# A change to a kernel

A Trainium2 kernel in raw Bass for eight cores. Each change is traced through the code before it is run; then its result is given, and at the end why.

## The inputs

From the reference program:

~~~python
D_MODEL = 1024
BATCH = 8
SEQ = 4096
DEPTH = 1
HEAD_DIM = 64
A_HEADS = D_MODEL // (2 * HEAD_DIM)
A_KV_HEADS = max(1, A_HEADS // 4)
A_WINDOW = 128
B_HEADS = D_MODEL // (2 * HEAD_DIM)
B_PATTERNS = ((128, 1), (512, 4), (2048, 16))
BLOCK = 128
ROPE_THETA = 10000.0
EPS = 1e-6
NEG = -1e30
A_WIDTH = A_HEADS * HEAD_DIM
A_KV_WIDTH = A_KV_HEADS * HEAD_DIM
B_WIDTH = B_HEADS * HEAD_DIM
MIX_WIDTH = A_WIDTH + B_WIDTH
IN_SPLITS = (A_WIDTH, A_KV_WIDTH, A_KV_WIDTH, A_WIDTH, B_WIDTH, B_WIDTH, B_WIDTH, B_WIDTH)
IN_WIDTH = sum(IN_SPLITS)
def setup_inputs(seed: int = 0) -> dict:
    key = jax.random.key(seed)
    ks = jax.random.split(key, 10)
    f32 = jnp.float32
    x = jax.random.normal(ks[0], (BATCH, SEQ, D_MODEL), f32)
    norm_gain = 1.0 + 0.1 * jax.random.normal(ks[1], (DEPTH, D_MODEL), f32)
    w_in = jax.random.normal(ks[2], (DEPTH, D_MODEL, IN_WIDTH), f32) * D_MODEL ** -0.5
    q_norm_a = 1.0 + 0.1 * jax.random.normal(ks[3], (DEPTH, HEAD_DIM), f32)
    k_norm_a = 1.0 + 0.1 * jax.random.normal(ks[4], (DEPTH, HEAD_DIM), f32)
    sinks_a = 0.5 * jax.random.normal(ks[5], (DEPTH, A_HEADS), f32)
    q_norm_b = 1.0 + 0.1 * jax.random.normal(ks[6], (DEPTH, HEAD_DIM), f32)
    k_norm_b = 1.0 + 0.1 * jax.random.normal(ks[7], (DEPTH, HEAD_DIM), f32)
    w_out = jax.random.normal(ks[8], (DEPTH, MIX_WIDTH, D_MODEL), f32) * MIX_WIDTH ** -0.5
    return {"x": x, "norm_gain": norm_gain, "w_in": w_in,
            "q_norm_a": q_norm_a, "k_norm_a": k_norm_a, "sinks_a": sinks_a,
            "q_norm_b": q_norm_b, "k_norm_b": k_norm_b, "w_out": w_out}
~~~

## The kernel

This version passes the check below. Parts that the changes do not touch are left out, as marked.

~~~python
import math
import numpy as np
import ml_dtypes
import concourse.bass as bass
import concourse.mybir as mybir
from collections import namedtuple
from contextlib import ExitStack
from concourse.bass_utils import run_bass_kernel_spmd
F32 = mybir.dt.float32
BF16 = mybir.dt.bfloat16
AF = mybir.ActivationFunctionType
ALU = mybir.AluOpType
S = 4096
D = 1024
E_IN = 3328
NCORES = 8
EPS = 1e-6
TB = 512
NTB = S // TB
NR, NA, NJJ = 4, 4, 32
C_QA, C_KA, C_VA, C_GA, C_QB, C_KB, C_VB, C_GB = 0, 512, 640, 768, 1280, 1792, 2304, 2816
QA, QB, KB = ([(_c + 128 * _i, _g, _k, _t + _i) for _i in range(4)]
              for _c, _g, _k, _t in ((C_QA, 0, "q", 0), (C_QB, 2, "q", 4), (C_KB, 3, "k", 1)))
QK = [(C_KA, 1, "k", 0), QA[0], QA[1], KB[0], QA[2], QA[3], KB[1], QB[0], QB[1], KB[2], QB[2], KB[3], QB[3]]
NQK = len(QK)
GATE = [C_GA + 128 * i for i in range(4)] + [C_GB + 128 * i for i in range(4)]
WCOLS = [512, 0, 1792, 256, 1280, 2048, 1536, 2304, 2560, 768, 1024, 2816, 3072]
def wblock(col):
    return next(i for i, a in enumerate(WCOLS) if a <= col < a + 256)
V_AFTER = {2: 0, 5: 1, 8: 2, 12: 3}
GROUPS = []
for _n in range(NTB):
    for _i in range(NQK):
        GROUPS.append((_n, "qk", _i))
        if _n and _i in V_AFTER:
            GROUPS.append((_n, "vb", V_AFTER[_i]))
    if _n == 0:
# ... lines 38 to 40 left out
NG = len(GROUPS) // NTB
def build_nc():
    nc = bass.Bass("TRN2", target_bir_lowering=False)
    dt = lambda name, shape, dtype, kind: nc.dram_tensor(name, shape, dtype, kind=kind).ap()
    x = dt("x", [S, D], F32, "ExternalInput")
    w_in = dt("w_in", [D, E_IN], F32, "ExternalInput")
    w_out = dt("w_out", [D, D], F32, "ExternalInput")
    gain_b = dt("gain_b", [128, D], F32, "ExternalInput")
    gvec = dt("gvec", [128, 4], F32, "ExternalInput")
    sinks_rep = dt("sinks_rep", [128, 4], F32, "ExternalInput")
    cosT = dt("cosT", [128, S], F32, "ExternalInput")
    sinT = dt("sinT", [128, S], F32, "ExternalInput")
    masks = dt("masks", [NMASK, 128, 2, 512], BF16, "ExternalInput")
    bones = dt("bones", [128, 128], BF16, "ExternalInput")
    rmat = dt("rmat", [128, 128], BF16, "ExternalInput")
    ident = dt("ident", [128, 128], BF16, "ExternalInput")
    out = dt("out", [S, D], F32, "ExternalOutput")
    QTs = dt("QTs", [8, 128, S], BF16, "Internal")
    KTs = dt("KTs", [5, 128, S], BF16, "Internal")
    GTs = dt("GTs", [8, 128, S], BF16, "Internal")
    VAs = dt("VAs", [S, 128], BF16, "Internal")
    VBs = dt("VBs", [S, 4, 128], BF16, "Internal")
    MTs = dt("MTs", [8, 128, S // 2], BF16, "Internal")
    with ExitStack() as ctx:
        sem = lambda n: ctx.enter_context(nc.semaphore(n))
        sems = lambda n, k: [sem(f"{n}{i}") for i in range(k)]
        sb = lambda n, s, d: ctx.enter_context(nc.sbuf_tensor(n, s, d))
        early = dict(Qc0=sb("Qc0", [128, S // NWIN], BF16), Kc0=sb("Kc0", [128, S], BF16),
                     Gc0=sb("Gc0", [128, S // NWIN], BF16), V1_0=sb("V1_0", [128, 17, 128], BF16),
                     mask_a=sb("mask_a", [128, 2, 512], BF16), ones_sb=sb("ones_sb", [128, 64], BF16),
                     sinkb=sb("sinkb", [128, 4], F32))
        with ExitStack() as c1:
            PB = projection_buffers(nc, c1)
        AB = attention_buffers(nc, ctx, early)
        OB = output_buffers(nc, ctx)
        OB.update(st_ps=AB["st_ps"], ol_ps=AB["ol_ps"], wo16=AB["wo16"], acc=AB["acc"], mixw=AB["mixw"])
        d_wo = sem("d_wo")
        P = project(nc, sem, sems, dict(x=x, w_in=w_in, gain_b=gain_b, gvec=gvec, cosT=cosT, sinT=sinT, bones=bones,
                                        rmat=rmat, ident=ident, QTs=QTs, KTs=KTs, GTs=GTs, VAs=VAs, VBs=VBs), PB)
        A = attend(nc, sem, sems, dict(masks=masks, sinks_rep=sinks_rep, w_out=w_out, QTs=QTs, KTs=KTs, GTs=GTs,
                                       VAs=VAs, VBs=VBs, MTs=MTs), AB, P, d_wo)
        O = output(nc, sem, sems, dict(x=x, MTs=MTs, out=out), OB, A, d_wo)
        def tensor(e):
            P["tensor"](e)
            A["tensor"](e)
            O["tensor"](e)
        def scalar(e):
            P["scalar"](e)
            A["scalar"](e)
            O["scalar"](e)
        def vector(e):
            P["vector"](e)
            A["vector"](e)
            O["vector"](e)
        def gpsimd(e):
            P["gpsimd"](e)
            A["gpsimd"](e)
        def sync(e):
            P["sync"](e, lambda: A["sync"](e, True))
            A["sync"](e, False)
            O["sync"](e)
# ... lines 102 to 108 left out
NXT, NCH, NSO, NSG, NPJ, NKP = 4, 5, 6, 4, 4, 2
def projection_buffers(nc, c1):
    sb = lambda n, s, d: c1.enter_context(nc.sbuf_tensor(n, s, d))
    with ExitStack() as c0:
        tr_ps = [c0.enter_context(nc.psum_tensor(f"tr_ps{i}", [128, 8, 128], BF16)) for i in range(4)]
    ps = lambda n, s: c1.enter_context(nc.psum_tensor(n, s, F32))
    return dict(
        w16=sb("w16", [128, 8, E_IN], BF16), gainb=sb("gainb", [128, D], F32), gv=sb("gv", [128, 4], F32),
        bones_sb=sb("bones_sb", [128, 128], BF16), rmat_sb=sb("rmat_sb", [128, 128], BF16),
# ... lines 118 to 132 left out
        ms_ps=[ps(f"ms_ps{i}", [128, TB]) for i in range(2)], rot_ps=[ps(f"rot_ps{i}", [128, TB]) for i in range(2)])
def project(nc, sem, sems, T, B):
    w16, gainb, gv, bones_sb, rmat_sb, ident_sb = (B[n] for n in ("w16", "gainb", "gv", "bones_sb", "rmat_sb", "ident_sb"))
    xt, xs16, junk16, ss, rstd, xsT = (B[n] for n in ("xt", "xs16", "junk16", "ss", "rstd", "xsT"))
# ... lines 137 to 150 left out
    def chain(n, i):
        return n * NQK + i
# ... lines 153 to 155 left out
    def wait_o16_free(e, k):
        if k >= NSO:
            if is_q(k - NSO):
                e.wait_ge(d_o16[k % NSO], 16 * qs_of_slot(k - NSO))
            else:
                e.wait_ge(s_kp, ks_upto(k - NSO))
# ... lines 162 to 164 left out
        n, kind, i = GROUPS[g - NPJ]
# ... lines 166 to 173 left out
    def pj(g):
        return pj_ps[g % NPJ]
    def wait_xsT(e, n):
        if n == 0:
            e.wait_ge(s_x0, 4)
        else:
            e.wait_ge(d_xsT[n % 2], 64 * ((n + 1) // 2))
    def load_x_tile(e, k):
        xv = T["x"].rearrange("(n j a r) d -> n r a j d", j=NJJ, a=NA, r=NR)
        for a in range(NA):
            e.dma_start(out=xt[k % NXT][32 * a:32 * a + 32, :], in_=xv[k // 4][k % 4][a]).then_inc(d_xt[k % NXT], 16)
    def stored(e, n):
        for s in range(NSO):
            e.wait_ge(d_o16[s], 16 * sum(is_q(k) for k in range(s, n * NQK, NSO)))
        for s in range(NKP):
            e.wait_ge(d_kp[s], 16 * len(range(s, ks_upto(n * NQK - 1), NKP)))
        for s in range(NSG):
            e.wait_ge(d_g16[s], 16 * len(range(s, n * 8, NSG)))
        for s in range(2):
            e.wait_ge(d_vst[s], 16 * 2 * n)
        e.wait_ge(d_vast, 16 * n)
    def tensor(e):
        def project_fm(n, g, col):
            wait_pj_free(e, g)
            wait_xsT(e, n)
            if n == 0:
                e.wait_ge(d_w[wblock(col)], 16)
            for dc in range(8):
                i = e.matmul(pj(g)[:], lhsT=w16[:, dc, col:col + 128], rhs=xsT[n % 2][:, dc, :],
                             start=(dc == 0), stop=(dc == 7))
            i.then_inc(s_pj, 1)
        def norm_and_rotate(k):
            e.wait_ge(s_sq, k + 1)
            if k >= 2:
                e.wait_ge(s_lnv, k - 1)
            e.matmul(ms_ps[k % 2][:], lhsT=bones_sb[:], rhs=sq16[k % NCH][:], start=True, stop=True).then_inc(s_ms, 1)
            e.wait_ge(s_qc, k + 1)
            if k >= 2:
                e.wait_ge(s_tb, k - 1)
            e.matmul(rot_ps[k % 2][:], lhsT=rmat_sb[:], rhs=qc16[k % NCH][:], start=True, stop=True).then_inc(s_rot, 1)
        def project_vb(n, g, j):
            wait_pj_free(e, g)
            if n == 0:
                e.wait_ge(d_w[wblock(C_VB)], 16)
                e.wait_ge(d_w[wblock(C_VB + 256)], 16)
            for dc in range(8):
                i = e.matmul(pj(g)[:], lhsT=xsT[n % 2][:, dc, j * 128:(j + 1) * 128], rhs=w16[:, dc, C_VB:C_VB + 512],
                             start=(dc == 0), stop=(dc == 7))
            i.then_inc(s_pj, 1)
        def project_va(n, g):
            wait_pj_free(e, g)
            for j in range(4):
                for dc in range(8):
                    i = e.matmul(pj(g)[:, 128 * j:128 * j + 128], lhsT=xsT[n % 2][:, dc, j * 128:(j + 1) * 128],
                                 rhs=w16[:, dc, C_VA:C_VA + 128], start=(dc == 0), stop=(dc == 7))
            i.then_inc(s_pj, 1)
        e.wait_ge(d_ident, 16)
        for j in range(4):
            e.wait_ge(s_xs16, j + 1)
            for c in range(8):
                i = e.transpose(out=tr_ps[j][:, c, :], in_=xs16[j][:, c * 128:(c + 1) * 128], identity=ident_sb[:])
            i.then_inc(s_tr, 1)
        for g, (n, kind, i) in enumerate(GROUPS):
            if kind == "qk":
                project_fm(n, g, QK[i][0])
            elif kind == "vb":
                project_vb(n, g, i)
            elif kind == "va":
                project_va(n, g)
            else:
                project_fm(n, g, GATE[i])
            if g and GROUPS[g - 1][1] == "qk":
                norm_and_rotate(chain(n, GROUPS[g - 1][2]))
    def scalar(e):
        def squares(k):
            e.wait_ge(d_xt[k % NXT], 64 * (k // NXT + 1))
            if k >= 1:
                e.wait_ge(s_ss, k)
            e.activation(out=junk16[:], in_=xt[k % NXT][:], func=AF.Square, accum_out=ss[:, k:k + 1]).then_inc(s_ss, 1)
        def rms(k0, k1):
            e.wait_ge(s_ss, k1)
            e.activation(out=rstd[:, k0:k1], in_=ss[:, k0:k1], func=AF.Ln, scale=1.0 / D, bias=EPS).then_inc(s_ln, k1 - k0)
            e.wait_ge(s_ln, k1)
            e.activation(out=rstd[:, k0:k1], in_=rstd[:, k0:k1], func=AF.Exp, scale=-0.5).then_inc(s_rs, k1 - k0)
# ... lines 258 to 281 left out
        def gate(n, g, gi):
            s = gi % NSG
            e.wait_ge(s_pj, g + 1)
            if n * 8 + gi >= NSG:
                e.wait_ge(d_g16[s], 16 * ((n * 8 + gi) // NSG))
            e.activation(out=g16[s][:], in_=pj(g)[:], func=AF.Silu).then_inc(s_g16, 1)
        def store_gate(n, gi):
            s = gi % NSG
            e.wait_ge(s_g16, n * 8 + gi + 1)
            e.dma_start(out=T["GTs"][gi][:, n * TB:(n + 1) * TB], in_=g16[s][:]).then_inc(d_g16[s], 16)
        def keep_turned(j):
            e.wait_ge(s_tr, j + 1)
            e.activation(out=xsT[0][:, :, j * 128:(j + 1) * 128], in_=tr_ps[j][:], func=AF.Copy).then_inc(s_x0, 1)
# ... lines 295 to 303 left out
        for g, (n, kind, i) in enumerate(GROUPS):
# ... lines 305 to 364 left out
        def copy_va(n, g):
            e.wait_ge(s_pj, g + 1)
            if n >= 1:
                e.wait_ge(d_vast, 16 * n)
            e.tensor_copy(out=vast[:], in_=pj(g)[:].rearrange("p (j e) -> p j e", j=4)).then_inc(s_va, 1)
        def keep_turned(j):
            e.wait_ge(s_tr, j + 1)
            e.tensor_copy(out=xsT[0][:, :, j * 128:(j + 1) * 128], in_=tr_ps[j][:]).then_inc(s_x0, 1)
# ... lines 373 to 378 left out
        for g, (n, kind, i) in enumerate(GROUPS):
# ... lines 380 to 397 left out
    def gpsimd(e):
        w_view = T["w_in"].rearrange("(c p) e -> p c e", p=128)
        def add(k):
            cs = k % NCH
            e.wait_ge(s_ta, k + 1)
            e.wait_ge(s_tb, k + 1)
            if k >= NCH:
                e.wait_ge(s_o16, k - NCH + 1)
            e.tensor_tensor(out=tc[cs][:], in0=ta[cs][:], in1=tb[cs][:], op=ALU.add).then_inc(s_tc, 1)
        def to_token_order(k):
            x = ks_upto(k) - 1
            e.wait_ge(s_o16, k + 1)
            if x >= NKP:
                e.wait_ge(d_kp[x % NKP], 16 * (x // NKP))
            e.tensor_copy(out=kp16[x % NKP][:].rearrange("p (j a r) -> p r a j", a=NA, r=NR),
                          in_=o16[k % NSO][:].rearrange("p (r a j) -> p r a j", a=NA, r=NR)).then_inc(s_kp, 1)
        for b, c in enumerate(WCOLS):
            if b == 1:
                e.wait_ge(d_xt[1], 64)
            e.dma_start(out=w16[:, :, c:c + 256], in_=w_view[:, :, c:c + 256]).then_inc(d_w[b], 16)
        for k in range(NTB * NQK):
            add(k)
            i = k % NQK
            for x in range(k - 4, k + 1) if i == NQK - 1 else (k - 4,):
                if i >= 4 and not is_q(x):
                    to_token_order(x)
    def sync(e, load_first_pair):
        vbv = T["VBs"].rearrange("(n j a r) m e -> n r a j m e", j=NJJ, a=NA, r=NR)
        vav = T["VAs"].rearrange("(n j a r) e -> n a j r e", j=NJJ, a=NA, r=NR)
        def load_x(k):
            if k >= NXT:
                e.wait_ge(s_xs16, k - NXT + 1)
            load_x_tile(e, k)
        def load_tables(n):
            if n >= 2:
                e.wait_ge(s_tb, (n - 1) * NQK)
            e.dma_start(out=cosb[n % 2][:], in_=T["cosT"][:, n * TB:(n + 1) * TB]).then_inc(d_cs[n % 2], 16)
            e.dma_start(out=sinb[n % 2][:], in_=T["sinT"][:, n * TB:(n + 1) * TB]).then_inc(d_cs[n % 2], 16)
        def store_qk(n, i):
            k = chain(n, i)
            cols = slice(n * TB, (n + 1) * TB)
            if is_q(k):
                e.wait_ge(s_o16, k + 1)
                e.dma_start(out=T["QTs"][QK[i][3]][:, cols], in_=o16[k % NSO][:]).then_inc(d_o16[k % NSO], 16)
            else:
                x = ks_upto(k) - 1
                e.wait_ge(s_kp, x + 1)
                e.dma_start(out=T["KTs"][QK[i][3]][:, cols], in_=kp16[x % NKP][:]).then_inc(d_kp[x % NKP], 16)
        def store_vb(n, j):
            k = n * 4 + j
            e.wait_ge(s_vb, k + 1)
            e.dma_start(out=vbv[n][j], in_=vst[k % 2][:]).then_inc(d_vst[k % 2], 16)
        def store_va(n):
            e.wait_ge(s_va, n + 1)
            e.dma_start(out=vav[n], in_=vast[:]).then_inc(d_vast, 16)
# ... lines 453 to 463 left out
        for n, kind, i in GROUPS:
            if kind == "qk":
# ... lines 466 to 472 left out
                if 0 < n < NTB - 1 and i in (3, 5, 7, 9):
                    turn_x(4 * (n + 1) + (i - 3) // 2)
                    if n + 2 < NTB:
                        load_x(4 * (n + 2) + (i - 3) // 2)
            elif kind == "vb":
                store_vb(n, i)
                if n == 0:
                    turn_x(4 + i)
                    load_x(8 + i)
            elif kind == "va":
                store_va(n)
            elif kind == "gate":
                if i == 0:
                    for x in range(NQK - 5, NQK):
                        store_qk(n, x)
                    if n == NTB - 2:
                        load_first_pair()
    return dict(tensor=tensor, scalar=scalar, vector=vector, gpsimd=gpsimd, sync=sync, stored=stored,
                s_pj=s_pj, s_g16=s_g16, s_lnv=s_lnv, s_tb=s_tb, s_va=s_va)
M_A1, M_B1, M_B4, M_B4F, M_B16, M_B16F = range(6)
NMASK = 6
LAG, NP = 3, 6
NWIN, NU = 2, 16
Job = namedtuple("Job", "u w c dil n r half mask col0 group first last")
Group = namedtuple("Group", "u w c kind n r last fin")
def make_jobs():
    jobs, groups = [], []
    for u in range(NU):
        w, c = u // 8, u % 8
        plans = []
        if c >= 4:
            for r in range(NR):
                plans.append(("res", 0, r, [(16, 0, r, h, M_B16, 0) for h in range(2)] if w else [(16, 0, r, 0, M_B16F, 0)]))
        for n in range(4 * w, 4 * w + 4):
            m1 = M_A1 if c < 4 else M_B1
            work = [(1, n, 0, h, m1, 128 if n == 0 and h == 0 else 0) for h in range(2)]
            if c >= 4:
                work += [(4, n, 0, h, M_B4, 0) for h in range(2)] if n else [(4, n, 0, 0, M_B4F, 0)]
            plans.append(("tok", n, 0, work))
        for kind, n, r, work in plans:
            for i, (dil, jn, jr, half, mask, col0) in enumerate(work):
                jobs.append(Job(u, w, c, dil, jn, jr, half, mask, col0, len(groups), i == 0, i == len(work) - 1))
            fin = sum(g.kind == "tok" for g in groups)
            groups.append(Group(u, w, c, kind, n, r, len(jobs) - 1, fin))
    return jobs, groups
JOBS, GROUPS_OUT = make_jobs()
NJ = len(JOBS)
ENDS = {g.last: i for i, g in enumerate(GROUPS_OUT)}
NFIN = sum(g.kind == "tok" for g in GROUPS_OUT)
UEND = [1 + max(k for k, j in enumerate(JOBS) if j.u == u) for u in range(NU)]
FEND = [4 * (u + 1) for u in range(NU)]
def attention_buffers(nc, ctx, E):
    sb = lambda n, s, d: ctx.enter_context(nc.sbuf_tensor(n, s, d))
    W = S // NWIN
    B = dict(E)
    B["Pb"] = [sb(f"Pb{i}", [128, 2, 512], BF16) for i in range(NP)]
    B["tot"] = [sb(f"tot{i}", [128, 2, TB], F32) for i in range(2)]
    B["Rt"] = [sb(f"Rt{i}", [128, TB], F32) for i in range(2)]
# ... lines 531 to 537 left out
    B["V16"] = [sb(f"V16_{i}", [128, 16, 2, 128], BF16) for i in range(2)]
    B["mask_b"] = sb("mask_b", [128, NMASK - 1, 2, 512], BF16)
    B["acc"] = sb("acc", [128, 2, W], F32)
    B["mixw"] = sb("mixw", [128, 8, W], BF16)
    B["wo16"] = sb("wo16", [128, 8, D], BF16)
    ps = lambda n: ctx.enter_context(nc.psum_tensor(n, [128, 2, 512], F32))
    B["st_ps"] = [ps(f"st_ps{i}") for i in range(2)]
    B["ol_ps"] = [ps(f"ol_ps{i}") for i in range(2)]
    return B
def attend(nc, sem, sems, T, B, P, d_wo):
    W = S // NWIN
    mask_a, mask_b, sinkb, ones_sb, wo16 = B["mask_a"], B["mask_b"], B["sinkb"], B["ones_sb"], B["wo16"]
    Qc, Kc, Gc, V1, V4, V16 = B["Qc"], B["Kc"], B["Gc"], B["V1"], B["V4"], B["V16"]
    Pb, acc, tot, Rt, M1, Mx, mixw, st_ps, ol_ps = (B[n] for n in ("Pb", "acc", "tot", "Rt", "M1", "Mx", "mixw", "st_ps", "ol_ps"))
    d_c2, d_mb = sem("d_c2"), sem("d_mb")
    d_q, d_k, d_g, d_mx = sems("d_q", 2), sems("d_k", 2), sems("d_g", 2), sems("d_mx", 2)
    d_v1, d_v4, d_v16 = sems("d_v1", 2), sems("d_v4", 2), sems("d_v16", 2)
    s_sink, s_ones = sem("s_sink"), sem("s_ones")
    s_st, s_exp, s_mask, s_pv = sem("s_st"), sem("s_exp"), sem("s_mask"), sem("s_pv")
    s_read = sem("s_read")
    s_ln, s_rec, s_m1, s_mg = sem("s_ln"), sem("s_rec"), sem("s_m1"), sem("s_mg")
    def b_groups(g):
        return sum(G.c >= 4 for G in GROUPS_OUT[:g])
    def wait_banks_free(e, g):
        if g < 2:
            return
        if GROUPS_OUT[g - 2].c >= 4:
            e.wait_ge(s_read, b_groups(g - 1))
        else:
            e.wait_ge(s_m1, GROUPS_OUT[g - 2].fin + 1)
    def tensor(e):
        def scores(k):
            J = JOBS[k]
            sl, st = J.u % 2, st_ps[k % 2]
            if k == 0:
                e.wait_ge(P["s_g16"], 8 * NTB)
            if k == 0 or JOBS[k - 1].u != J.u:
                e.wait_ge(d_k[sl], 16 * sum(2 if v % 8 < 4 else 1 for v in range(sl, J.u + 1, 2)))
                e.wait_ge(d_q[sl], 16 * (J.u // 2 + 1))
            if k >= 2:
                e.wait_ge(s_exp, k - 1)
            tokens = lambda t: t.rearrange("p (n q j) -> p n q j", q=16, j=NJJ)
            quarter = lambda t: t.rearrange("p (n r i) -> p n r i", r=NR, i=128)
            def qk(t0, queries, col, width):
                for h in range(2):
                    p = slice(64 * h, 64 * h + 64)
                    i = e.matmul(st[:, h, col:col + width], lhsT=Kc[sl][p, t0:t0 + 127 * J.dil + 1:J.dil],
                                 rhs=queries(Qc[sl][p, :]), start=True, stop=True)
                return i
            nq = J.n - 4 * J.w
            if J.dil == 1:
                def run(kb, qb, m, col):
                    return qk(TB * J.n + 128 * kb, lambda t: tokens(t)[:, nq, :, 8 * qb:8 * (qb + m)], col, 128 * m)
                b0 = 2 * J.half
                if J.col0 == 0:
                    run(b0 - 1, b0, 1, 0)
                run(b0, b0, 2, 128)
                i = run(b0 + 1, b0 + 1, 1, 384)
            elif J.dil == 4:
                def res(n, r, col):
                    return qk(TB * n + r, lambda t: quarter(t)[:, nq, r, :], col, 128)
                if J.mask == M_B4F:
                    for r in range(NR):
                        i = res(J.n, r, 128 * r)
                else:
                    for x in range(2):
                        res(J.n - 1, 2 * J.half + x, 256 * x)
                        i = res(J.n, 2 * J.half + x, 256 * x + 128)
            else:
                def res16(w, a, col):
                    return qk(W * w + 4 * a + J.r, lambda t: tokens(t)[:, :, 4 * J.r + a, :], col, 128)
                if J.mask == M_B16F:
                    for a in range(NA):
                        i = res16(0, a, 128 * a)
                else:
                    for x in range(2):
                        res16(J.w - 1, 2 * J.half + x, 256 * x)
                        i = res16(J.w, 2 * J.half + x, 256 * x + 128)
            i.then_inc(s_st, 1)
        def values(k):
            J = JOBS[k]
            sl, pb, ol = J.u % 2, Pb[k % NP], ol_ps[J.group % 2]
            first_of_unit = k == 0 or JOBS[k - 1].u != J.u
            e.wait_ge(s_mask, k + 1)
            if J.dil == 16 and first_of_unit:
                e.wait_ge(d_v16[sl], 256 * sum(v % 8 >= 4 for v in range(sl, J.u + 1, 2)))
            if J.dil == 1 and J.half == 0 and J.n == 4 * J.w:
                e.wait_ge(d_v1[sl], 16 * (J.u // 2 + 1))
            if J.dil == 4 and J.half == 0 and J.n == 4 * J.w:
                e.wait_ge(d_v4[sl], 64 * sum(v % 8 >= 4 for v in range(sl, J.u + 1, 2)))
            if k == 0:
                e.wait_ge(s_ones, 1)
                e.wait_ge(P["s_lnv"], NTB * NQK)
                e.wait_ge(P["s_tb"], NTB * NQK)
                e.wait_ge(P["s_va"], NTB)
            if J.first:
                wait_banks_free(e, J.group)
            def pv(v, col, width, at):
                begin = J.first and col == J.col0
                for t in range(2):
                    for h in range(2):
                        p = slice(64 * h, 64 * h + 64)
                        i = e.matmul(at(ol[p, t, :]), lhsT=ones_sb[:] if t else v[h], rhs=pb[:, h, col:col + width],
                                     start=begin, stop=J.last and col + width == 512, skip_group_check=True)
                return i
            def heads(tile):
                if J.c < 4:
                    kv = J.c // 2
                    return [tile[:, 64 * kv:64 * kv + 64]] * 2
                return [tile[:, 0:64], tile[:, 64:128]]
            if J.dil == 1:
                def run(kb, qb, m, col):
                    tile = heads(V1[sl][:, 4 * (J.n - 4 * J.w) + kb + 1, :])
                    return pv(tile, col, 128 * m,
                              lambda t: t.rearrange("p (q j) -> p q j", j=NJJ)[:, :, 8 * qb:8 * (qb + m)])
                b0 = 2 * J.half
                if J.col0 == 0:
                    run(b0 - 1, b0, 1, 0)
                run(b0, b0, 2, 128)
                i = run(b0 + 1, b0 + 1, 1, 384)
            elif J.dil == 4:
                def res(n, r, col):
                    tile = heads(V4[sl][:, r, n - 4 * J.w + 1, :])
                    return pv(tile, col, 128, lambda t: t[:, 128 * r:128 * r + 128])
                if J.mask == M_B4F:
                    for r in range(NR):
                        i = res(J.n, r, 128 * r)
                else:
                    for x in range(2):
                        res(J.n - 1, 2 * J.half + x, 256 * x)
                        i = res(J.n, 2 * J.half + x, 256 * x + 128)
            else:
                def res16(w, a, col):
                    tile = heads(V16[sl][:, 4 * a + J.r, w, :])
                    return pv(tile, col, 128,
                              lambda t: t.rearrange("p (n a j) -> p n a j", a=NA, j=NJJ)[:, :, a, :])
                if J.mask == M_B16F:
                    for a in range(NA):
                        i = res16(0, a, 128 * a)
                else:
                    for x in range(2):
                        a = 2 * J.half + x
                        res16(J.w - 1, a, 256 * x)
                        i = res16(J.w, a, 256 * x + 128)
            i.then_inc(s_pv, 1)
        for k in range(NJ + LAG):
            if k < NJ:
                scores(k)
            if k >= LAG:
                values(k - LAG)
    ended = lambda k, before: ENDS.get(k - LAG - before)
    def scalar(e):
        e.wait_ge(d_c2, 32)
        e.activation(out=sinkb[:], in_=sinkb[:], func=AF.Exp).then_inc(s_sink, 1)
        e.wait_ge(s_sink, 1)
        def exponentials(k):
            J = JOBS[k]
            e.wait_ge(s_st, k + 1)
            if k >= NP:
                e.wait_ge(s_pv, k - NP + 1)
            e.activation(out=Pb[k % NP][:, :, J.col0:], in_=st_ps[k % 2][:, :, J.col0:], func=AF.Exp).then_inc(s_exp, 1)
        def reciprocal(g):
            G = GROUPS_OUT[g]
            f = G.fin
            if f >= 2:
                e.wait_ge(s_m1, f - 1)
            if G.c < 4:
                e.wait_ge(s_pv, G.last + 1)
                e.activation(out=Rt[f % 2][:], in_=ol_ps[g % 2][:, 1, :], func=AF.Ln,
                             bias=sinkb[:, G.c:G.c + 1]).then_inc(s_ln, 1)
            else:
                e.wait_ge(s_read, b_groups(g + 1))
                e.activation(out=Rt[f % 2][:], in_=tot[f % 2][:, 1, :], func=AF.Ln).then_inc(s_ln, 1)
            e.wait_ge(s_ln, f + 1)
            e.activation(out=Rt[f % 2][:], in_=Rt[f % 2][:], func=AF.Exp, scale=-1.0).then_inc(s_rec, 1)
        for k in range(NJ + LAG + 3):
            if k < NJ:
                exponentials(k)
            g = ended(k, 2)
            if g is not None and GROUPS_OUT[g].kind == "tok" and GROUPS_OUT[g].c >= 4:
                reciprocal(g)
            g = ended(k, 0)
            if g is not None and GROUPS_OUT[g].c < 4:
                reciprocal(g)
    def vector(e):
        def mask(k):
            J = JOBS[k]
            if k == 0:
                e.wait_ge(d_c2, 32)
            if J.c >= 4:
                e.wait_ge(d_mb, 16)
            e.wait_ge(s_exp, k + 1)
            m = mask_a[:] if J.mask == M_A1 else mask_b[:, J.mask - 1]
            e.tensor_tensor(out=Pb[k % NP][:, :, J.col0:], in0=Pb[k % NP][:, :, J.col0:],
                            in1=m[:, :, J.col0:], op=ALU.mult).then_inc(s_mask, 1)
        def keep_residues(g):
            G = GROUPS_OUT[g]
            e.wait_ge(s_pv, G.last + 1)
            if b_groups(g):
                e.wait_ge(s_read, b_groups(g))
            dst = acc[:].rearrange("p t (n r i) -> p t n r i", r=NR, i=128)[:, :, :, G.r, :]
            src = ol_ps[g % 2][:].rearrange("p t (n i) -> p t n i", i=128)
            e.tensor_copy(out=dst, in_=src).then_inc(s_read, 1)
        def add_residues(g):
            G = GROUPS_OUT[g]
            f, nq = G.fin, G.n - 4 * G.w
            e.wait_ge(s_pv, G.last + 1)
            e.wait_ge(s_read, b_groups(g))
            if f >= 2:
                e.wait_ge(s_m1, f - 1)
            e.tensor_tensor(out=tot[f % 2][:], in0=ol_ps[g % 2][:], in1=acc[:, :, TB * nq:TB * nq + TB],
                            op=ALU.add).then_inc(s_read, 1)
        def divide(g):
            G = GROUPS_OUT[g]
            f = G.fin
            e.wait_ge(s_rec, f + 1)
            if f >= 2:
                e.wait_ge(s_mg, f - 1)
            num = ol_ps[g % 2][:, 0, :] if G.c < 4 else tot[f % 2][:, 0, :]
            e.tensor_tensor(out=M1[f % 2][:], in0=num, in1=Rt[f % 2][:], op=ALU.mult).then_inc(s_m1, 1)
        for k in range(NJ + LAG + 4):
            if k < NJ:
                mask(k)
            g = ended(k, 3)
            if g is not None and GROUPS_OUT[g].kind == "tok" and GROUPS_OUT[g].c >= 4:
                divide(g)
            g = ended(k, 1)
            if g is not None and GROUPS_OUT[g].c < 4:
                divide(g)
            g = ended(k, 0)
            if g is not None and GROUPS_OUT[g].kind == "res":
                keep_residues(g)
            elif g is not None and GROUPS_OUT[g].c >= 4:
                add_residues(g)
    def gpsimd(e):
        e.memset(ones_sb[:], 1.0).then_inc(s_ones, 1)
        wo_view = T["w_out"].rearrange("(c p) e -> p c e", p=128)
        for G in GROUPS_OUT:
            if G.kind == "res":
                continue
            f, b, nq = G.fin, G.fin % 2, G.n - 4 * G.w
            if f == 8:
                P["stored"](e, NTB)
                e.wait_ge(P["s_pj"], NG * NTB)
            if 8 <= f < 16:
                e.dma_start(out=wo16[:, f - 8, :], in_=wo_view[:, f - 8, :]).then_inc(d_wo, 16)
            e.wait_ge(s_m1, f + 1)
            e.wait_ge(d_g[G.u % 2], 16 * (G.u // 2 + 1))
            if G.w == 0:
                if f >= 2:
                    e.wait_ge(d_mx[b], 16 * (f // 2))
                e.tensor_tensor(out=Mx[b][:], in0=M1[b][:], in1=Gc[G.u % 2][:, TB * nq:TB * nq + TB], op=ALU.mult).then_inc(s_mg, 1)
                e.wait_ge(s_mg, f + 1)
                e.dma_start(out=T["MTs"][G.c][:, TB * G.n:TB * G.n + TB], in_=Mx[b][:]).then_inc(d_mx[b], 16)
            else:
                e.tensor_tensor(out=mixw[:, G.c, TB * nq:TB * nq + TB], in0=M1[b][:], in1=Gc[G.u % 2][:, TB * nq:TB * nq + TB],
                                op=ALU.mult).then_inc(s_mg, 1)
        for b in range(2):
            e.wait_ge(d_mx[b], 16 * (NFIN // 4))
    def mixed(e, n):
        f = FEND[8 * (n // 4) + 6] + n % 4
        if n < NTB // 2:
            e.wait_ge(d_mx[f % 2], 16 * (f // 2 + 1))
        else:
            e.wait_ge(s_mg, f + 1)
    def done(e, b):
        if b < 2:
            e.wait_ge(s_exp, NJ)
        else:
            e.wait_ge(s_read, b_groups(len(GROUPS_OUT)))
    def sync(e, first):
        v_rows = lambda m: T["VBs"][:, m - 1, :] if m else T["VAs"]
        def load_keys_and_queries(u):
            w, c, sl = u // 8, u % 8, u % 2
            if u >= 2:
                e.wait_ge(s_st, UEND[u - 2])
            k0 = 0 if w == 0 or c >= 4 else W - TB
            ks = slice(k0, W * (w + 1))
            if c < 4:
                src = T["KTs"][0][64 * (c // 2):64 * (c // 2) + 64, ks]
                e.dma_start(out=Kc[sl][0:64, ks], in_=src).then_inc(d_k[sl], 16)
                e.dma_start(out=Kc[sl][64:128, ks], in_=src).then_inc(d_k[sl], 16)
            else:
                e.dma_start(out=Kc[sl][:, ks], in_=T["KTs"][c - 3][:, ks]).then_inc(d_k[sl], 16)
            e.dma_start(out=Qc[sl][:], in_=T["QTs"][c][:, W * w:W * w + W]).then_inc(d_q[sl], 16)
        def load_values(u):
            w, c, sl = u // 8, u % 8, u % 2
            m = 0 if c < 4 else c - 3
            if u >= 2:
                e.wait_ge(s_pv, UEND[u - 2])
            t1, n1 = (W * w - 128, 17) if w else (0, 16)
            if c >= 4:
                keys = v_rows(m)[0:W * (w + 1), :].rearrange("(b i r) e -> r i b e", i=128, r=16)
                for r in range(16):
                    e.dma_start(out=V16[sl][:, r, 0:w + 1, :], in_=keys[r]).then_inc(d_v16[sl], 16)
            e.dma_start(out=V1[sl][:, 17 - n1:, :],
                        in_=v_rows(m)[t1:W * (w + 1), :].rearrange("(b i) e -> i b e", i=128)).then_inc(d_v1[sl], 16)
            if c >= 4:
                t4, n4 = (W - TB, 5) if w else (0, 4)
                keys = v_rows(m)[t4:W * (w + 1), :].rearrange("(b i r) e -> r i b e", i=128, r=4)
                for r in range(4):
                    e.dma_start(out=V4[sl][:, r, 5 - n4:, :], in_=keys[r]).then_inc(d_v4[sl], 16)
        def load_gates(u):
            if u >= 2:
                e.wait_ge(s_mg, FEND[u - 2])
            e.dma_start(out=Gc[u % 2][:], in_=T["GTs"][u % 8][:, W * (u // 8):W * (u // 8) + W]).then_inc(d_g[u % 2], 16)
        if first:
            P["stored"](e, NTB // 2)
            e.dma_start(out=mask_a[:], in_=T["masks"][M_A1]).then_inc(d_c2, 16)
            e.dma_start(out=sinkb[:], in_=T["sinks_rep"]).then_inc(d_c2, 16)
            load_keys_and_queries(0)
            load_values(0)
            load_gates(0)
            return
        e.wait_ge(P["s_pj"], NG * NTB)
        for u in range(1, NU):
            load_keys_and_queries(u)
            load_values(u)
            load_gates(u)
            if u == 1:
                P["stored"](e, NTB)
                e.dma_start(out=mask_b[:], in_=T["masks"][1:].rearrange("m p h f -> p m h f")).then_inc(d_mb, 16)
    return dict(tensor=tensor, scalar=scalar, vector=vector, gpsimd=gpsimd, sync=sync, mixed=mixed, done=done)
def output_buffers(nc, ctx):
    sb = lambda n, s, d: ctx.enter_context(nc.sbuf_tensor(n, s, d))
    return dict(mt=[sb(f"mt{i}", [128, 8, TB], BF16) for i in range(2)],
                x3=[sb(f"x3_{i}", [128, D], F32) for i in range(NX)])
NX = 4
def output(nc, sem, sems, T, B, A, d_wo):
    NT = 4 * NTB
    mt, x3, wo16, mixw = B["mt"], B["x3"], B["wo16"], B["mixw"]
    o3 = [B["acc"][:].rearrange("p t (i d) -> p (t i) d", d=D)[:, i, :] for i in range(4)]
    op_ps = B["st_ps"] + B["ol_ps"]
    d_mt, d_x3, d_o3 = sems("d_mt", 2), sems("d_x3", NX), sems("d_o3", 4)
    s_op, s_o3 = sem("s_op"), sem("s_o3")
    def tensor(e):
        e.wait_ge(d_wo, 8 * 16)
        for k in range(NT):
            n, j, pb = k // 4, k % 4, op_ps[k % 4]
            if n < NTB // 2:
                e.wait_ge(d_mt[n % 2], 16 * (n // 2 + 1))
            else:
                A["mixed"](e, n)
            rows = mt[n % 2][:, :, j * 128:(j + 1) * 128] if n < NTB // 2 else mixw[:, :, (4 * (n - NTB // 2) + j) * 128:][:, :, :128]
            if k < 4:
                A["done"](e, k)
            else:
                e.wait_ge(s_o3, k - 3)
            for half in range(2):
                for cc in range(8):
                    i = e.matmul(pb[:, half, :], lhsT=rows[:, cc, :],
                                 rhs=wo16[:, cc, 512 * half:512 * half + 512], start=(cc == 0), stop=(cc == 7))
            i.then_inc(s_op, 1)
    def vector(e):
        for k in range(NT):
            e.wait_ge(s_op, k + 1)
            e.wait_ge(d_x3[k % NX], 64 * (k // NX + 1))
            if k >= 4:
                e.wait_ge(d_o3[k % 4], 64 * (k // 4))
            e.tensor_tensor(out=o3[k % 4].rearrange("p (t d) -> p t d", t=2), in0=op_ps[k % 4][:],
                            in1=x3[k % NX][:].rearrange("p (t d) -> p t d", t=2), op=ALU.add).then_inc(s_o3, 1)
    def scalar(e):
        ov = T["out"].rearrange("(n j a r) d -> n r a j d", j=NJJ, a=NA, r=NR)
        for k in range(NT):
            e.wait_ge(s_o3, k + 1)
            for a in range(NA):
                e.dma_start(out=ov[k // 4][k % 4][a], in_=o3[k % 4][32 * a:32 * a + 32, :]).then_inc(d_o3[k % 4], 16)
        for s in range(4):
            e.wait_ge(d_o3[s], 64 * (NT // 4))
    def sync(e):
        xv = T["x"].rearrange("(n j a r) d -> n r a j d", j=NJJ, a=NA, r=NR)
        mt_view = T["MTs"].rearrange("c p t -> p c t")
        def load_mt(n):
            A["mixed"](e, n)
            if n >= 2:
                e.wait_ge(s_op, 4 * (n - 1))
            e.dma_start(out=mt[n % 2][:], in_=mt_view[:, :, n * TB:(n + 1) * TB]).then_inc(d_mt[n % 2], 16)
        def load_x(k):
            if k >= NX:
                e.wait_ge(s_o3, k - NX + 1)
            for a in range(NA):
                e.dma_start(out=x3[k % NX][32 * a:32 * a + 32, :], in_=xv[k // 4][k % 4][a]).then_inc(d_x3[k % NX], 16)
        load_mt(0)
        for k in range(NX):
            load_x(k)
        for n in range(NTB):
            if n + 1 < NTB // 2:
                load_mt(n + 1)
            for j in range(4):
                k = n * 4 + j
                if k + NX < NT:
                    load_x(k + NX)
    return dict(tensor=tensor, scalar=scalar, vector=vector, sync=sync)
_NC_CACHE = {}
def token_order():
    n, r, a, j = np.meshgrid(np.arange(NTB), np.arange(NR), np.arange(NA), np.arange(NJJ), indexing="ij")
    return (TB * n + 16 * j + 4 * a + r).reshape(-1)
def _consts():
    half = 32
    inv = (np.float32(10000.0) ** (-np.arange(half, dtype=np.float32) / np.float32(half))).astype(np.float32)
    pos = token_order().astype(np.float32)
    ang = (pos[:, None] * inv[None, :]).astype(np.float32)
# ... lines 940 to 944 left out
    bf = ml_dtypes.bfloat16
    tok = token_order().reshape(NTB, NR * NA, NJJ)
    runs = lambda n, b, m=1: tok[n, :, 8 * b:8 * (b + m)].reshape(-1)
    keys = lambda t0, dil=1: t0 + dil * np.arange(128)
    def seen(k, q, dil, reach):
        d = q[None, :] - k[:, None]
        return ((d >= 0) & (d <= reach * dil) & (d % dil == 0)).astype(np.float32)
    def row(reach):
        return np.concatenate([seen(keys(384), runs(1, 0), 1, reach), seen(keys(512), runs(1, 0, 2), 1, reach),
                               seen(keys(640), runs(1, 1), 1, reach)], axis=1)
    q4, q16 = tok[1].reshape(NR, -1)[0], tok[4:8, 0].reshape(-1)
    prev4, diag4 = seen(keys(0, 4), q4, 4, 128), seen(keys(512, 4), q4, 4, 128)
    prev16, diag16 = seen(keys(0, 16), q16, 16, 128), seen(keys(2048, 16), q16, 16, 128)
    tiles = {M_A1: row(127), M_B1: row(128), M_B4: np.concatenate([prev4, diag4] * 2, axis=1),
             M_B4F: np.concatenate([diag4] * 4, axis=1), M_B16: np.concatenate([prev16, diag16] * 2, axis=1),
             M_B16F: np.concatenate([diag16] * 4, axis=1)}
    masks = np.stack([np.stack([tiles[i], tiles[i]], axis=1) for i in range(NMASK)]).astype(bf)
    head = np.arange(128) // 64
    bones = ((head[:, None] == head[None, :]).astype(np.float32) / 64.0).astype(bf)
# ... lines 964 to 970 left out
    rmat = rmat.astype(bf)
    return dict(cosT=cosT, sinT=sinT, masks=masks, bones=bones, rmat=rmat, ident=np.eye(128, dtype=np.float32).astype(bf))
def kernel(x, norm_gain, w_in, q_norm_a, k_norm_a, sinks_a, q_norm_b, k_norm_b, w_out):
    x = np.asarray(x, dtype=np.float32)
# ... lines 975 to 980 left out
    gvec = np.stack([np.tile(f32(q_norm_a).reshape(64), 2), np.tile(f32(k_norm_a).reshape(64), 2),
                     np.tile(f32(q_norm_b).reshape(64), 2), np.tile(f32(k_norm_b).reshape(64), 2)], axis=1)
    sinks_rep = np.ascontiguousarray(np.repeat(f32(sinks_a).reshape(4, 2).T, 64, axis=0))
# ... lines 984 to 989 left out
~~~

## The check

Each version is built for the chip and then run in the instruction-level simulator with its race detector on. The run must end, and the outputs must be finite and agree with the reference within bounds. A version can fail by a data race, a semaphore race, a deadlock, NaN or inf, wrong values, a read of memory that it has not written, or a refusal by the build. The simulator fills memory that was never written with NaN and refuses most reads of bytes that still belong to an earlier tile. The race detector takes semaphore waits and drains, with what follows from them, as order. Queue order serves between TensorE's matmuls and transposes, except in the row-tile case below; on another engine it does not order a compute instruction's write after an earlier compute instruction's read, whatever the distance. It also counts as data races, when nothing orders them, two engines on one PSUM bank and 32-partition quadrant, reads included; two matmuls from different row tiles of one tiling mode into one bank and quadrant; and two Pool instructions in which different Q7 cores both read or both write the same 16 partitions, the cores being counted from each operand's start partition. A wait on an engine's compute instruction covers its earlier compute instructions. Most reads of SBUF or PSUM bytes last written under another tensor's name are refused, padding included.

## Change 1, to the kernel above

~~~diff
--- before.py
+++ after.py
@@ -77,9 +77,12 @@
         d_wo = sem("d_wo")
         P = project(nc, sem, sems, dict(x=x, w_in=w_in, gain_b=gain_b, gvec=gvec, cosT=cosT, sinT=sinT, bones=bones,
                                         rmat=rmat, ident=ident, QTs=QTs, KTs=KTs, GTs=GTs, VAs=VAs, VBs=VBs), PB)
-        A = attend(nc, sem, sems, dict(masks=masks, sinks_rep=sinks_rep, w_out=w_out, QTs=QTs, KTs=KTs, GTs=GTs,
-                                       VAs=VAs, VBs=VBs, MTs=MTs), AB, P, d_wo)
-        O = output(nc, sem, sems, dict(x=x, MTs=MTs, out=out), OB, A, d_wo)
+        OS = dict(d_mt=sems("d_mt", 2), d_x3=sems("d_x3", NX), d_o3=sems("d_o3", 4), s_op=sem("s_op"), s_o3=sem("s_o3"),
+                  d_xo=sems("d_xo", NX), s_pc=sem("s_pc"), s_xa=sem("s_xa"))
+        AB.update(mt=OB["mt"], x3=OB["x3"])
+        A = attend(nc, sem, sems, dict(x=x, out=out, masks=masks, sinks_rep=sinks_rep, w_out=w_out, QTs=QTs, KTs=KTs, GTs=GTs,
+                                       VAs=VAs, VBs=VBs, MTs=MTs), AB, P, OS, d_wo)
+        O = output(nc, sem, sems, dict(x=x, MTs=MTs, out=out), OB, A, OS, d_wo)
         def tensor(e):
             P["tensor"](e)
             A["tensor"](e)
@@ -518,6 +521,9 @@
 JOBS, GROUPS_OUT = make_jobs()
 NJ = len(JOBS)
 ENDS = {g.last: i for i, g in enumerate(GROUPS_OUT)}
+HOSTS = [G for G in GROUPS_OUT if G.w and G.c >= 4 and G.kind == "tok"]
+NPIECE = len(HOSTS)
+PIECE = {G.last - 2 + part: (q, part) for q, G in enumerate(HOSTS) for part in range(2)}
 NFIN = sum(g.kind == "tok" for g in GROUPS_OUT)
 UEND = [1 + max(k for k, j in enumerate(JOBS) if j.u == u) for u in range(NU)]
 FEND = [4 * (u + 1) for u in range(NU)]
@@ -544,11 +550,13 @@
     B["st_ps"] = [ps(f"st_ps{i}") for i in range(2)]
     B["ol_ps"] = [ps(f"ol_ps{i}") for i in range(2)]
     return B
-def attend(nc, sem, sems, T, B, P, d_wo):
+def attend(nc, sem, sems, T, B, P, OS, d_wo):
     W = S // NWIN
     mask_a, mask_b, sinkb, ones_sb, wo16 = B["mask_a"], B["mask_b"], B["sinkb"], B["ones_sb"], B["wo16"]
     Qc, Kc, Gc, V1, V4, V16 = B["Qc"], B["Kc"], B["Gc"], B["V1"], B["V4"], B["V16"]
     Pb, acc, tot, Rt, M1, Mx, mixw, st_ps, ol_ps = (B[n] for n in ("Pb", "acc", "tot", "Rt", "M1", "Mx", "mixw", "st_ps", "ol_ps"))
+    mt, x3 = B["mt"], B["x3"]
+    d_mt, d_x3, d_xo, s_pc, s_xa = (OS[n] for n in ("d_mt", "d_x3", "d_xo", "s_pc", "s_xa"))
     d_c2, d_mb = sem("d_c2"), sem("d_mb")
     d_q, d_k, d_g, d_mx = sems("d_q", 2), sems("d_k", 2), sems("d_g", 2), sems("d_mx", 2)
     d_v1, d_v4, d_v16 = sems("d_v1", 2), sems("d_v4", 2), sems("d_v16", 2)
@@ -632,6 +640,8 @@
                 e.wait_ge(P["s_va"], NTB)
             if J.first:
                 wait_banks_free(e, J.group)
+                if J.group and GROUPS_OUT[J.group - 1] in HOSTS:
+                    e.wait_ge(s_xa, HOSTS.index(GROUPS_OUT[J.group - 1]) + 1)
             def pv(v, col, width, at):
                 begin = J.first and col == J.col0
                 for t in range(2):
@@ -680,11 +690,26 @@
                         res16(J.w - 1, a, 256 * x)
                         i = res16(J.w, a, 256 * x + 128)
             i.then_inc(s_pv, 1)
+        def piece(q, part, g):
+            t = q // 2
+            n, j = t // 4, t % 4
+            if part == 0:
+                wait_banks_free(e, g + 1)
+                e.wait_ge(d_mt[n % 2], 16 * (n // 2 + 1))
+                if q == 0:
+                    e.wait_ge(d_wo, 8 * 16)
+            for cc in range(4 * part, 4 * part + 4):
+                i = e.matmul(ol_ps[(g + 1) % 2][:, 0, :], lhsT=mt[n % 2][:, cc, 128 * j:128 * j + 128],
+                             rhs=wo16[:, cc, 512 * (q % 2):512 * (q % 2) + 512], start=(cc == 0), stop=(cc == 7))
+            if part == 1:
+                i.then_inc(s_pc, 1)
         for k in range(NJ + LAG):
             if k < NJ:
                 scores(k)
             if k >= LAG:
                 values(k - LAG)
+            if k - LAG in PIECE:
+                piece(*PIECE[k - LAG], JOBS[k - LAG].group)
     ended = lambda k, before: ENDS.get(k - LAG - before)
     def scalar(e):
         e.wait_ge(d_c2, 32)
@@ -755,6 +780,12 @@
                 e.wait_ge(s_mg, f - 1)
             num = ol_ps[g % 2][:, 0, :] if G.c < 4 else tot[f % 2][:, 0, :]
             e.tensor_tensor(out=M1[f % 2][:], in0=num, in1=Rt[f % 2][:], op=ALU.mult).then_inc(s_m1, 1)
+        def add_x(q, g):
+            t, half = q // 2, q % 2
+            e.wait_ge(s_pc, q + 1)
+            e.wait_ge(d_x3[t % NX], 64 * (t // NX + 1))
+            rows = x3[t % NX][:, 512 * half:512 * half + 512]
+            e.tensor_tensor(out=rows, in0=ol_ps[(g + 1) % 2][:, 0, :], in1=rows, op=ALU.add).then_inc(s_xa, 1)
         for k in range(NJ + LAG + 4):
             if k < NJ:
                 mask(k)
@@ -769,12 +800,20 @@
                 keep_residues(g)
             elif g is not None and GROUPS_OUT[g].c >= 4:
                 add_residues(g)
+            if PIECE.get(k - LAG, (0, 0))[1] == 1:
+                add_x(PIECE[k - LAG][0], JOBS[k - LAG].group)
     def gpsimd(e):
         e.memset(ones_sb[:], 1.0).then_inc(s_ones, 1)
         wo_view = T["w_out"].rearrange("(c p) e -> p c e", p=128)
+        ov = T["out"].rearrange("(n j a r) d -> n r a j d", j=NJJ, a=NA, r=NR)
         for G in GROUPS_OUT:
             if G.kind == "res":
                 continue
+            if G in HOSTS and HOSTS.index(G) % 2:
+                t = HOSTS.index(G) // 2
+                e.wait_ge(s_xa, 2 * t + 2)
+                for a in range(NA):
+                    e.dma_start(out=ov[t // 4][t % 4][a], in_=x3[t % NX][32 * a:32 * a + 32, :]).then_inc(d_xo[t % NX], 16)
             f, b, nq = G.fin, G.fin % 2, G.n - 4 * G.w
             if f == 8:
                 P["stored"](e, NTB)
@@ -794,6 +833,8 @@
                                 op=ALU.mult).then_inc(s_mg, 1)
         for b in range(2):
             e.wait_ge(d_mx[b], 16 * (NFIN // 4))
+        for s in range(NX):
+            e.wait_ge(d_xo[s], 64 * len(range(s, NPIECE // 2, NX)))
     def mixed(e, n):
         f = FEND[8 * (n // 4) + 6] + n % 4
         if n < NTB // 2:
@@ -805,6 +846,7 @@
             e.wait_ge(s_exp, NJ)
         else:
             e.wait_ge(s_read, b_groups(len(GROUPS_OUT)))
+            e.wait_ge(s_xa, NPIECE)
     def sync(e, first):
         v_rows = lambda m: T["VBs"][:, m - 1, :] if m else T["VAs"]
         def load_keys_and_queries(u):
@@ -841,6 +883,12 @@
             if u >= 2:
                 e.wait_ge(s_mg, FEND[u - 2])
             e.dma_start(out=Gc[u % 2][:], in_=T["GTs"][u % 8][:, W * (u // 8):W * (u // 8) + W]).then_inc(d_g[u % 2], 16)
+        def load_x(t):
+            xv = T["x"].rearrange("(n j a r) d -> n r a j d", j=NJJ, a=NA, r=NR)
+            if t >= NX:
+                e.wait_ge(d_xo[t % NX], 64 * (t // NX))
+            for a in range(NA):
+                e.dma_start(out=x3[t % NX][32 * a:32 * a + 32, :], in_=xv[t // 4][t % 4][a]).then_inc(d_x3[t % NX], 16)
         if first:
             P["stored"](e, NTB // 2)
             e.dma_start(out=mask_a[:], in_=T["masks"][M_A1]).then_inc(d_c2, 16)
@@ -854,6 +902,16 @@
             load_keys_and_queries(u)
             load_values(u)
             load_gates(u)
+            if u == 11:
+                mt_view = T["MTs"].rearrange("c p t -> p c t")
+                for n in range(2):
+                    mixed(e, n)
+                    e.dma_start(out=mt[n][:], in_=mt_view[:, :, n * TB:(n + 1) * TB]).then_inc(d_mt[n], 16)
+                for t in range(NX):
+                    load_x(t)
+            if u >= 14:
+                for t in (2 * u - 24, 2 * u - 23):
+                    load_x(t)
             if u == 1:
                 P["stored"](e, NTB)
                 e.dma_start(out=mask_b[:], in_=T["masks"][1:].rearrange("m p h f -> p m h f")).then_inc(d_mb, 16)
@@ -863,70 +921,64 @@
     return dict(mt=[sb(f"mt{i}", [128, 8, TB], BF16) for i in range(2)],
                 x3=[sb(f"x3_{i}", [128, D], F32) for i in range(NX)])
 NX = 4
-def output(nc, sem, sems, T, B, A, d_wo):
-    NT = 4 * NTB
+def output(nc, sem, sems, T, B, A, OS, d_wo):
+    NT, T0 = 4 * NTB, NPIECE // 2
     mt, x3, wo16, mixw = B["mt"], B["x3"], B["wo16"], B["mixw"]
     o3 = [B["acc"][:].rearrange("p t (i d) -> p (t i) d", d=D)[:, i, :] for i in range(4)]
     op_ps = B["st_ps"] + B["ol_ps"]
-    d_mt, d_x3, d_o3 = sems("d_mt", 2), sems("d_x3", NX), sems("d_o3", 4)
-    s_op, s_o3 = sem("s_op"), sem("s_o3")
+    d_mt, d_x3, d_o3, d_xo, s_op, s_o3, s_pc = (OS[n] for n in ("d_mt", "d_x3", "d_o3", "d_xo", "s_op", "s_o3", "s_pc"))
     def tensor(e):
-        e.wait_ge(d_wo, 8 * 16)
-        for k in range(NT):
+        for k in range(T0, NT):
             n, j, pb = k // 4, k % 4, op_ps[k % 4]
             if n < NTB // 2:
                 e.wait_ge(d_mt[n % 2], 16 * (n // 2 + 1))
+                rows = mt[n % 2][:, :, j * 128:(j + 1) * 128]
             else:
                 A["mixed"](e, n)
-            rows = mt[n % 2][:, :, j * 128:(j + 1) * 128] if n < NTB // 2 else mixw[:, :, (4 * (n - NTB // 2) + j) * 128:][:, :, :128]
-            if k < 4:
-                A["done"](e, k)
+                rows = mixw[:, :, (4 * (n - NTB // 2) + j) * 128:][:, :, :128]
+            if k < T0 + 4:
+                A["done"](e, k % 4)
             else:
-                e.wait_ge(s_o3, k - 3)
+                e.wait_ge(s_o3, k - T0 - 3)
             for half in range(2):
                 for cc in range(8):
                     i = e.matmul(pb[:, half, :], lhsT=rows[:, cc, :],
                                  rhs=wo16[:, cc, 512 * half:512 * half + 512], start=(cc == 0), stop=(cc == 7))
             i.then_inc(s_op, 1)
     def vector(e):
-        for k in range(NT):
-            e.wait_ge(s_op, k + 1)
+        for k in range(T0, NT):
+            e.wait_ge(s_op, k - T0 + 1)
             e.wait_ge(d_x3[k % NX], 64 * (k // NX + 1))
-            if k >= 4:
-                e.wait_ge(d_o3[k % 4], 64 * (k // 4))
+            if k >= T0 + 4:
+                e.wait_ge(d_o3[k % 4], 64 * ((k - T0) // 4))
             e.tensor_tensor(out=o3[k % 4].rearrange("p (t d) -> p t d", t=2), in0=op_ps[k % 4][:],
                             in1=x3[k % NX][:].rearrange("p (t d) -> p t d", t=2), op=ALU.add).then_inc(s_o3, 1)
     def scalar(e):
         ov = T["out"].rearrange("(n j a r) d -> n r a j d", j=NJJ, a=NA, r=NR)
-        for k in range(NT):
-            e.wait_ge(s_o3, k + 1)
+        for k in range(T0, NT):
+            e.wait_ge(s_o3, k - T0 + 1)
             for a in range(NA):
                 e.dma_start(out=ov[k // 4][k % 4][a], in_=o3[k % 4][32 * a:32 * a + 32, :]).then_inc(d_o3[k % 4], 16)
         for s in range(4):
-            e.wait_ge(d_o3[s], 64 * (NT // 4))
+            e.wait_ge(d_o3[s], 64 * ((NT - T0) // 4))
     def sync(e):
         xv = T["x"].rearrange("(n j a r) d -> n r a j d", j=NJJ, a=NA, r=NR)
         mt_view = T["MTs"].rearrange("c p t -> p c t")
         def load_mt(n):
+            e.wait_ge(s_pc, 8 * (n - 1))
             A["mixed"](e, n)
-            if n >= 2:
-                e.wait_ge(s_op, 4 * (n - 1))
             e.dma_start(out=mt[n % 2][:], in_=mt_view[:, :, n * TB:(n + 1) * TB]).then_inc(d_mt[n % 2], 16)
         def load_x(k):
-            if k >= NX:
-                e.wait_ge(s_o3, k - NX + 1)
+            if k < T0 + NX:
+                e.wait_ge(d_xo[k % NX], 64 * (k // NX))
+            else:
+                e.wait_ge(s_o3, k - T0 - NX + 1)
             for a in range(NA):
                 e.dma_start(out=x3[k % NX][32 * a:32 * a + 32, :], in_=xv[k // 4][k % 4][a]).then_inc(d_x3[k % NX], 16)
-        load_mt(0)
-        for k in range(NX):
+        load_mt(2)
+        load_mt(3)
+        for k in range(T0, NT):
             load_x(k)
-        for n in range(NTB):
-            if n + 1 < NTB // 2:
-                load_mt(n + 1)
-            for j in range(4):
-                k = n * 4 + j
-                if k + NX < NT:
-                    load_x(k + NX)
     return dict(tensor=tensor, scalar=scalar, vector=vector, sync=sync)
 _NC_CACHE = {}
 def token_order():
~~~

### Trace

1. The hunks in order.
 - build_nc: `OS` makes d_mt, d_x3, d_o3, s_op, s_o3 early and adds d_xo (4), s_pc, s_xa; mt and x3 go to `attend`.
 - Tables: `HOSTS`, `NPIECE`, `PIECE`.
 - `values`: a new wait on s_xa. New `piece` writes bank `ol_ps[(g + 1) % 2][:, 0, :]`.
 - Vector `add_x`: that bank plus x3, into x3.
 - Pool: stores of x3 to out on d_xo, with a final wait.
 - `done`: adds s_xa.
 - Sync: x and mt loads at u = 11, 14, 15.
 - `output`: starts at T0, the s_op, s_o3 and d_o3 counts shifted, loads rewritten.

2. Table sizes. HOSTS are the tok groups with w = 1, c >= 4: u = 12..15, four each, so NPIECE = 16 and T0 = 8. For n = 4..7 such a group has two dil-1 and two dil-4 jobs, so the jobs are last-3..last. PIECE keys are last-2 and last-1, inside the group and never shared. q = 0..15 gives t = q // 2 = 0..7 and half q % 2. Each (t, half) pair occurs once, and out tiles 0..7 are covered.

3. Is the borrowed bank free when `piece` writes? Group g-1 last used `ol_ps[(g + 1) % 2]`. `wait_banks_free(e, g + 1)` looks at `GROUPS_OUT[g - 1]`, which is a res group of the same unit or the previous tok group, so c >= 4, and waits `s_read >= b_groups(g)`. Vector increments s_read in group order in keep_residues and add_residues, and b_groups(g) includes g-1. Later reads for those groups go to tot and acc, not PSUM. For the final g, index g-1 still exists. Free.

4. Who uses the bank next? Group g+1, whose first job now waits `s_xa >= HOSTS.index(...) + 1`. add_x(q) reads the bank after `s_pc >= q + 1`, and its increment is that wait's value. Between part 0 and part 1 the PE issues scores into st_ps and values into `ol_ps[g % 2]`, which are other banks. A host at a unit's end is followed by a res group; its first job takes the same wait. After the last host there is no next group, and `done` waits `s_xa >= NPIECE` for b = 2, 3.

5. Do accumulation bits survive? The piece runs cc = 0..3 with start at cc = 0, then 4..7, in a bank nothing else touches in between. The Trainium skill's PSUM page limits the clear to the whole bank on the written quadrants, and `ol_ps[g % 2]` is in different banks. The next group's `begin` matmuls on partitions 0-63 and 64-127 clear all four quadrants in both t banks. Lhs is [128,128] and rhs [128,512] BF16, so one bank of output with K = 128; no row-tile mix arises with the K = 128 `pv`. No problem here.

6. Can PE and Vector block each other? Piece part 1 sits in PE iteration last-1+LAG and add_x in Vector's iteration of the same number. Vector first does mask(last+2), needing exp and scores(last+2), which PE issues at the head of that iteration. The s_read for part 0 (PE iteration last-2+LAG) comes from Vector iteration last-4+LAG for tok after tok. values(last-1) needs mask(last-1), three iterations back. The new s_xa wait is in PE iteration last+1+LAG, two after add_x. Each wait points backwards.

7. Can Pool's new `e.wait_ge(s_xa, 2 * t + 2)` stall the chain? Take HOSTS[1], fin f. Pool has already gated f-1, which needs divide(f-1) at Vector iteration last_{f-1}+LAG+3 = last_f-1+LAG. That is the iteration holding add_x(1), and divide comes earlier in the body. Of Pool, that divide needs only `s_mg >= f - 2`, given by fin f-3, gated before. So add_x(1) is reached with Pool waiting on nothing later. HOSTS[15] repeats the shape: no further jobs, but Vector's loop runs to NJ+LAG+3.

8. Source data for the pieces. At u = 11, sync calls `mixed(e, 0)`: f = FEND[6] = 28, d_mx[0] >= 240, i.e. fins 0, 2, .., 28. `mixed(e, 1)`: f = 29, d_mx[1] >= 240. Column block n of MTs uses f = 4c + n, with the same parity, and Pool waits for each earlier store on that semaphore, so the count is not met by fin 30. mt[0] and mt[1] are filled whole; d_mt[n] reaches 16, the piece's need for n = 0, 1. d_wo >= 128 is waited at q = 0 and covers later pieces and `output` by PE program order.

9. May mt and x3 be written that early, over freed projection bytes? Before u = 11 sync has waited all of s_pj, `stored(e, NTB)` at u = 1, s_st and s_pv through unit 9, and s_mg FEND[9]. Those waits cover the projection instructions of PE, Vector (through s_mask into s_pv), Scalar (s_exp) and Pool. The buffer list is partly left out, but any engine access in it precedes these counts. x3 and mt are written in full under their own names before reading.

10. x3 recycling. Loads t = 0..3 at u = 11 take no slot wait: first use. add_x waits `64 * (t // NX + 1)`. Stores: t = 0 at HOSTS[1], t = 1 at HOSTS[3], t = 2 at HOSTS[5], t = 3 at HOSTS[7]. At u = 14 sync loads t = 4, 5 after d_xo[0], d_xo[1] >= 64, both from unit 12, before unit 14's gates are even loaded. At u = 15, t = 6, 7 need stores from unit 13. Unit 14's pieces use t = 4, 5 and unit 15's use 6, 7. Could sync hold back keys needed for progress? load_x follows the unit's own loads, and its d_xo waits depend on units 12 and 13 only, already supplied. No cycle.

11. Is store against in-place add ordered? s_xa >= 2t+2 covers both halves. A reload waits the store's full 64; a second store on d_xo[s] needs that reload, so increments do not mix. add_x has one PSUM input, one SBUF input and F32 output, legal for Vector. DMAs from Pool are F32 SBUF to DRAM.

12. `output` boundaries. load_mt(2) waits s_pc 8 (tiles 0..3 on mt[0]), load_mt(3) 16; PE waits d_mt >= 32. load_x(8..11) wait d_xo >= 128: stores t = s and s+4. load_x(12) waits s_o3 >= 1, tile 8's read. Vector at k = 8 waits d_x3[0] >= 192: loads 0, 4, 8. At k = 31 it needs 512: eight loads.

13. PE in `output`: k = 8..11 use `done(e, k % 4)`; k = 12 waits s_o3 >= 1, tile 8 on the same pair. Vector at k = 12 waits d_o3 >= 64 and k = 31 waits 64*5. Scalar's final count is 64*6, six tiles per slot. All agree.

14. First overwrite of acc by o3: is the last add_residues read ordered before it? Queue order alone would not do on Vector. The final divide waits `s_rec >= f + 1`, and reciprocal waited `s_read >= b_groups(g + 1)`. That orders the read before the write.

15. Removed waits: `s_op >= 4*(n-1)` in load_mt is replaced by s_pc, since only mt slots used by pieces get reloaded; the old d_wo wait moved to q = 0. Six semaphores are added; the hidden project names are not shown, so a name clash cannot be judged. SBUF and PSUM sizes do not change.

16. Weighing. No step left a fault. The riskiest access is the piece's write into the neighbouring accumulator bank, closed before by `wait_banks_free(e, g + 1)` and after by the s_xa wait in `values`. The forecast is that this version should pass; remaining doubt lies in the group check on the interleaved accumulation and in the unseen lines.

Verdict before the run: it passes the check (chance of passing: 88 in 100).

### Result

The version passed the check. It also gave the right result on a Trainium2 chip.

## Why change 1 passed

A near version deadlocked:

~~~text
DeadlockException: Deadlock detected!
simulate(): machine quiescent with 5 timeline(s) still parked — deadlock:
  Core 0: ACT waits for PE, PE waits for DVE, DVE waits for ACT.
  Core 0: ACT is stuck at I-10560 (EventSemaphore, just before kernel.py:723): s_st (Sem197) is 4 and must be >= 5. PE I-3008 (Matmult, kernel.py:592) would add 1, but comes 15 instructions after I-2993, where PE is stuck; 231 more instructions would add to it.
[cut]
~~~

From that version to this one:

~~~diff
--- before.py
+++ after.py
@@ -641,5 +641,5 @@
             if J.first:
                 wait_banks_free(e, J.group)
-                if GROUPS_OUT[J.group - 1] in HOSTS:
+                if J.group and GROUPS_OUT[J.group - 1] in HOSTS:
                     e.wait_ge(s_xa, HOSTS.index(GROUPS_OUT[J.group - 1]) + 1)
             def pv(v, col, width, at):
~~~

The easiest break is the new wait in `values`. The pieces borrow `ol_ps[(g + 1) % 2]`, so a group that follows a host must wait until `add_x` has read that bank. The test looks at `GROUPS_OUT[J.group - 1]`. For group 0 that index is -1, which in Python names the last group: unit 15, tok, n = 7, a member of `HOSTS` at index 15. Without the guard, `values(0)` would therefore wait for `s_xa` 16, which needs all sixteen pieces, and PE issues those later. `if J.group and` skips it.

The near version differs in that guard alone, and its message fits. With `LAG` 3, PE issues `scores(0)` to `scores(3)` and then blocks in `values(0)`, so `s_st` is 4. ACT wants 5 for `exponentials(4)`, DVE wants ACT's exponential for `mask(4)`, and PE wants DVE's `add_x`. The message does not print PE's semaphore, but the differing line only skips a wait on `s_xa`, and without that wait the version passes. The count of 15 instructions agrees: the eight matmuls of `values(0)`, the `s_exp` wait and the six matmuls of `scores(4)` follow the `s_xa` wait, which is the last wait in `values(0)`.

For real hosts, `wait_banks_free(e, g + 1)` orders the piece after the old reader, and `s_xa` orders the next group after `add_x`. Vector reaches that add two iterations before PE's wait. The rule, from the code: a wait's increments must not depend on instructions queued behind it.

The trace in hindsight. Steps 3, 4 and 6 decided it: the bank is freed before the piece by `wait_banks_free(e, g + 1)`, held until `s_xa`, and the Vector add comes two iterations before PE's wait. The omission is in step 4: it followed only groups that come after a host and did not try group 0, where index -1 names the last host and only `J.group and` avoids the deadlock.

Step 9 rested partly on the left-out buffer list, step 15 on unseen semaphore names, and step 16 left the group check open. The pass settles these for the build and simulator: no name clash, refused accumulation or reported race. The chip result was also right.

To carry over. When a new wait is chosen by looking at the previous group in a list, work out the first group by hand: index -1 names the last one, and its count may come only from instructions queued behind that wait.
